# A change to a kernel

A Trainium2 kernel in raw Bass. Each change is traced through the code before it is run; then its result is given, and at the end why.

## The inputs

From the reference program:

~~~python
D_MODEL = 1024
BATCH = 1
SEQ = 256
DEPTH = 2
D_MIX = D_MODEL
W_GROUP = D_MIX // 4
HEAD_DIM = 64
ROT_DIM = HEAD_DIM // 4
ROPE_THETA = 500000.0
Q_BLOCK = 128
EPS = 1e-6
DSA_HEADS = W_GROUP // HEAD_DIM
IDX_HEADS = 8
IDX_DIM = 32
IDX_ROT = IDX_DIM // 4
DSA_TOPK = 256
NSA_HEADS = W_GROUP // HEAD_DIM
CMP_LEN = 32
CMP_STRIDE = 16
SLC_BLOCK = 64
SLC_TOPN = 16
WINDOW = 512
CONV_WIDTH = 3
POOL_GROUPS = 4
POOL_WINDOWS = (2, 4, 8, 16)
POOL_CH = W_GROUP // POOL_GROUPS
D_IN = sum(w for _, w in IN_SPLITS)
take_rows = jax.vmap(lambda a, i: a[i])
GRID_W = 64
CTX_LEN = 256
D_FF = 2816
GLA_HEADS = 4
GLA_DK = 64
GLA_DV = 128
GLA_QK = GLA_HEADS * GLA_DK
GLA_V = GLA_HEADS * GLA_DV
GLA_RANK = 16
GLA_TAU = 16.0
GLA_CHUNK = 64
MLA_HEADS = 4
MLA_D_NOPE = 128
MLA_D_ROPE = 64
MLA_D_V = 128
MLA_D_CQ = 384
MLA_D_CKV = 128
MLA_SCALE = (MLA_D_NOPE + MLA_D_ROPE) ** -0.5
NA_HEADS = 16
NA_HEAD_DIM = 64
NA_KH = 8
NA_KW = 16
ROPE_BASE = 10000.0
N_EVEN = (DEPTH + 1) // 2
def setup_inputs(seed=0):
    out = dict(first_inputs(seed))
    for name, value in second_inputs(seed + 1).items():
        if name != "x":
            out[name + "_2"] = value
    return out
def setup_inputs(seed=0):
    import zlib
    import numpy as np
    out = dict(_drawn_inputs(seed))
    spreads = {}
    factors = {'pe_cmp': 8.0,
     'gla_wg2_b_2': 2.948,
     'gla_norm_g_2': 8.0,
     'mla_q_norm_g_2': 8.0,
     'mla_kv_norm_g_2': 8.0,
     'na_rpb_2': 5.028}
    for name, (base, spread) in spreads.items():
        noise = np.random.default_rng([zlib.crc32(name.encode()), seed]).standard_normal(out[name].shape)
        drawn = base * np.exp(spread * noise) if base else spread * noise
        out[name] = __import__('jax').numpy.asarray(drawn.astype(out[name].dtype))
    for name, factor in factors.items():
        out[name] = (out[name] * factor).astype(out[name].dtype)
    return out
~~~

## The kernel

This version passes the check below. Parts that the changes do not touch are left out, as marked.

~~~python
from contextlib import ExitStack
import numpy as np
import concourse.bass as bass
from concourse import mybir
F32 = mybir.dt.float32
F32R = mybir.dt.float32r
ALU = mybir.AluOpType
ACT = mybir.ActivationFunctionType
AX = mybir.AxisListType.X
P = 128
D = 1024
KT = D // P
T = 256
DEPTH = 2
# ... lines 15 to 18 left out
ALPHA = (2 * DEPTH) ** 0.25
# ... lines 20 to 32 left out
GROUP = 12
ADA_N = 6
def layer_plan():
# ... lines 36 to 40 left out
    after, j = {}, 0
    for u in range(-1, 6):
        after[u] = []
        for _ in range(ADA_AT.get(u, 0)):
# ... lines 45 to 53 left out
def stage_table():
    runs = []
    for l in range(DEPTH):
        runs.append((f"layer{l}", len(PLAN), SLAB))
    for l in range(DEPTH):
# ... lines 59 to 67 left out
START, SIZE, KIND = {}, [], []
for _name, _n, _f in RUNS:
    START[_name] = len(SIZE)
    SIZE += [{"vb": KT * 148}.get(_name, _f)] * _n
    KIND += [kind for kind, _ in PLAN] if _name.startswith("layer") else ["dense"] * _n
for _l in range(DEPTH):
# ... lines 74 to 82 left out
FIRSTS = [START[n] for n in ("ffi100", "even", "ffi200", "ffi110", "odd", "ffi210")]
# ... lines 84 to 112 left out
CONST, CONST_N = columns([("ident", P), ("ones", P), ("permA", P), ("permI", P), ("permM", P), ("pairsum", GROUP)])
C1, C1_N = columns([("ropeA", 2 * T), ("ropeI", 2 * T), ("ropeC", 32), ("tri", T), ("cmpm", 32), ("invc", 2 * T)])
C2, C2_N = columns([("ropeM", 2 * T), ("gmask", 2 * P), ("reset", 2 * T)])
VEC, VEC_N = columns([("norm", DEPTH * KT), ("fnorm", KT), ("conv", DEPTH * 6), ("pscale", DEPTH * 2), ("pe", DEPTH * 32),
                      ("adab", DEPTH * 72), ("c", 2 * KT), ("bg", 4), ("gnorm", 1), ("qnorm", 3), ("kvnorm", 1)])
SML, SML_N = columns([("poolw", DEPTH * 2 * P), ("wg2", 2 * P)])
class Idx:
    def __init__(self, base, reg=None):
        self.base, self.reg = base, reg
    def __add__(self, n):
        return Idx(self.base + n, self.reg)
    @property
    def slot(self):
        return BANKED[self.base] % RING
    @property
    def turn(self):
        return BANKED[self.base] // RING
    @property
    def lent(self):
        return self.base - BANKED[self.base]
    @property
    def d(self):
        return BANKED[self.base]
    @property
    def par(self):
        return self.d % 2
    def count(self, per_group, at_zero):
        return at_zero if self.reg is None else self.reg * per_group + at_zero
def build(nc, a):
    ctx = ExitStack()
    sems = {}
    def sig(name):
        if name not in sems:
            sems[name] = ctx.enter_context(nc.semaphore(name))
        return sems[name]
    with ctx:
        base = [(nc.sbuf_base + 63) // 64 * 64]
        limit = nc.sbuf_usable_end
        def fixed(name, shape, dt=F32):
            n = int(np.prod(shape[1:])) * 4
            t = nc.alloc_sbuf_tensor_at(name, shape, dt, offset=base[0])
            base[0] += (n + 31) // 32 * 32
            return t
        raw_at = base[0]
        raw = fixed("raw", [P, RING, SLAB])
        rest = nc.alloc_sbuf_tensor_at("rest", [P, RING, SLAB], F32R, offset=raw_at)
        wh = fixed("wh", [P, RING, SLAB], F32R)
        x_at = base[0]
        X = fixed("X", [P, KT, 2 * T])
        xh = fixed("xh", [P, KT, 2 * T], F32R)
        xl = fixed("xl", [P, KT, 2 * T], F32R)
# ... lines 164 to 170 stand in the diff
        tiny = fixed("tiny", [P, 144])
        tiny2 = fixed("tiny2", [P, T])
        one = fixed("one", [P, 1])
        arena0 = base[0]
        ends = {}
        def phase(spec):
            out, o = {}, arena0
            for name, shape, *dt in spec:
                n = (int(np.prod(shape[1:])) * 4 + 31) // 32 * 32
                out[name] = nc.alloc_sbuf_tensor_at(name, shape, dt[0] if dt else F32, offset=o)
                o += n
                ends[name] = o
            assert o <= limit, (spec[0][0], o - limit)
            return out
        def cst(name, tab=None, at=None):
            at, tab = at or CONST, tab or const
            o, n = at[name]
            return tab[:, o:o + n]
        def vcol(name, i, n=1):
            o, _ = VEC[name]
            return vec[:, o + i:o + i + n]
        ident, ones = cst("ident"), cst("ones")
        PS = ctx.enter_context(nc.psum_tensor("PS", [P, 8, 512], F32))
        slab_full = [sig(f"slab_full{s}") for s in range(RING)]
        lent_full = [sig(f"lent_full{s}") for s in range(LENT_RING)]
        hi_done, slab_used = sig("hi_done"), sig("slab_used")
        lo_done = {"dve": sig("lo_done_dve")}
        drained = [sig("drained_even"), sig("drained_odd")]
        chunk_full = [sig(f"chunk_full{s}") for s in range(CHUNK_RING)]
        chunk_used, cond_in, cond_ready = sig("chunk_used"), sig("cond_in"), sig("cond_ready")
        vec_in, const_in, acts_in, acts2_in = sig("vec_in"), sig("const_in"), sig("acts_in"), sig("acts2_in")
        out_stored = sig("out_stored")
        dve_step, act_step = sig("dve_step"), sig("act_step")
        b1 = phase([("CZ", [P, KT, 64]), ("TR", [P, 512]), ("c1", [P, C1_N]), ("MIX", [P, 8, T]), ("SM", [P, 4, 2, T]),
                    ("QK", [P, 7, T]), ("QI", [P, 3, T]), ("PT", [P, 2, 2, 512]), ("AB", [P, P + T]), ("CC", [P, 2, T]), ("CX", [P, 2, T]), ("CB", [P, 2, T]),
                    ("DU", [P, 2, 16 + T]), ("SG", [P, 8, T]), ("VT", [P, 2, T]), ("VW", [P, 2, 148]),
                    ("KC", [P, 2, 16]), ("VC", [16, P]), ("UP", [P, 2, 2 + T]), ("W2", [P, 2, 16 + T])])
# ... lines 208 to 213 stand in the diff
                    ("OA", [P, 4, 2 * T])])
        ml = phase([("c2_", [P, C2_N]), ("PR", [P, 4, 512]), ("LK_", [P, 2, 2 * T]),
                    ("PTM", [P, 4, 512]), ("CQ_", [P, 4, 2 * T]),
                    ("RS_", [P, 4, 2 * T]), ("SQ_", [P, 4, 2 * T]), ("QN", [P, 4, 2 * T]),
                    ("QR", [P, 2, 2 * T]), ("KN", [P, 4, 2 * T]), ("VM", [P, 4, 512])])
        od = phase([("nmask", [P, 64]), ("RPB", [P, 16, 7, 64]), ("NQ", [P, 8, T]), ("NK", [P, 8, 2 * T]),
                    ("NV", [P, 4, 1024]), ("NP", [P, 4, 512]), ("NPT", [P, 4, 512])])
        def turns_of(name):
            n = next(r[1] for r in RUNS if r[0] == name)
            turns = (n - (START[name] + n == NSLABS)) // 4
            return turns if turns >= 2 else 0
        def runs_of(eng, name, step):
            s0, n = START[name], dict((r[0], r[1]) for r in RUNS)[name]
            turns = turns_of(name)
            if turns:
                with eng.Fori(0, turns) as it:
                    for u in range(4):
                        step(Idx(s0 + u, it), it * 4 + u)
            for k in range(4 * turns, n):
                step(Idx(s0 + k), k)
        def steps_of(name, step):
            for k in range(dict((r[0], r[1]) for r in RUNS)[name]):
                step(Idx(START[name] + k), k)
        def width(i, after):
            turns = 1
            if i.reg is not None:
                turns = next(turns_of(name) for name, n, _ in RUNS if START[name] <= i.base < START[name] + n)
# ... lines 241 to 260 left out
        def act_ahead(act, i):
            n = 0 if i.base - 1 in FIRSTS else 2 if i.base in FIRSTS else next_split(i)
            if n:
                split_hi(act, i + n, width(i, n))
        def dve_ahead(dve, i):
            n = 0 if i.base - 1 in FIRSTS else 2 if i.base in FIRSTS else next_split(i)
# ... lines 267 to 271 left out
        def slab_begin(pe, i):
            wait_split(pe, i)
            if i.d >= 2:
                pe.wait_ge(drained[i.par], i.count(2, i.d // 2))
# ... lines 276 to 342 left out
            dve.reciprocal(out, out).then_inc(ready, 1)
        def act_root(act, out):
            roots["act"] += 1
            act.wait_ge(on["var_ready"], roots["act"])
            act.activation(out, out, ACT.Sqrt).then_inc(on["root_done"], 1)
        def bc(ap, n):
            return ap.unsqueeze(1).broadcast_to([ap.shape[0], n, ap.shape[1]])
        def bl(ap, n):
            return ap.unsqueeze(len(ap.shape)).broadcast_to(list(ap.shape) + [n])
        UNITS = ["SW", "C", "A0", "S1", "W1", "A1"]
        UN = len(UNITS)
        CTX_PARTS = ((0, 1, 2), (3, 4, 5), (6, 7))
        CZ, TR, c1 = b1["CZ"], b1["TR"], b1["c1"]
        SMF = b1["SM"][:, :, :, :].rearrange("p a b c -> p (a b c)")
        CXF = b1["CX"][:, :, :].rearrange("p c t -> p (c t)")
        BLK = b1["PT"][:, 0, 0, :].rearrange("p (v n j) -> p v n j", v=2, n=16)
        ccol = lambda name: cst(name, c1, C1)
        PTC = [b1[n][:, 0:2, :].rearrange("p a t -> p (a t)") for n in ("QI", "CB")]
        SEGS = {"A0": 4, "SW": 8, "C": 8, "S1": 4, "W1": 4, "A1": 4}
        KEYS = {"A0": P, "SW": P, "C": NCMP, "S1": T, "W1": T, "A1": T}
        AL = nc.alloc_sbuf_tensor_at("AL", [P, 1024], F32, offset=ends["CX"] - 4 * T * 4)
        SM3 = [b1["SM"][:, 0:2, :, :].rearrange("p a b c -> p (a b c)"), b1["SM"][:, 2:4, :, :].rearrange("p a b c -> p (a b c)"), AL[:, :]]
        def score_banks(u):
            return (4, 0)[u % 2]
        def segments(u):
# ... lines 368 to 374 stand in the diff
                    ln_sum z_out z_in z_ln ge_in ge_done kq_ready kd_t kdt_done att_out att_masked u_out s_ready og_out oa_done
                    gq_sum gq_sq mg_hi mg_lo mg_ready cq_sq cq_sum cq_ready cq_hi cq_lo qk2_ready rm_out c2_in c3_in qkv_ready""".split()
        on = {n: sig(n) for n in names}
        block = ctx.enter_context(nc.Block())
        STAGE_OF = {base: m for m, steps in CHUNK_STEPS.items() for base, _ in steps}
        ADA = ff["SQ"][:, :, :].rearrange("p (s a) n -> p s (a n)", s=CHUNK_RING)
        CBR = ff["CBR"]
        @block.sync
        def _(sp):
            def load_chunks(base):
                for n in CHUNKS_OF.get(base, ()):
                    m = STAGE_OF[base]
                    if n in (0, CHUNKS_END[0], CHUNKS_END[2]):
                        sp.wait_ge(on["xm_lo"], KT * (m + 1))
                    if n >= CHUNK_RING:
                        sp.wait_ge(chunk_used, n - CHUNK_RING + 1)
                    sp.dma_start(ADA[:, n % CHUNK_RING, :], a["adat"][n]).then_inc(chunk_full[n % CHUNK_RING], 16)
            sp.dma_start(X[:, KT // 2:, 0:T], a["x"][:, KT // 2:, :]).then_inc(acts2_in, 16)
            for name, n, f in RUNS:
                def load(i, k, name=name):
                    if KIND[i.base] in WHOLE:
                        if i.lent >= LENT_RING:
                            sp.wait_ge(slab_used, LENT[i.lent - LENT_RING] + 1)
                        sp.dma_start(lent[i.lent % LENT_RING], a[name][k].rearrange("p (k n) -> p k n", k=KT))\
                            .then_inc(lent_full[i.lent % LENT_RING], 16)
# ... lines 400 to 404 left out
                    src = a[name][bass.ds(k, 1)].rearrange("a p n -> p (a n)") if i.reg is not None else a[name][k]
                    f = SIZE[i.base]
                    sp.dma_start(raw[:, i.slot, 0:f], src[:, 0:f]).then_inc(slab_full[i.slot], 16)
                if name.startswith("layer"):
                    for k in LOAD_ORDER:
                        load(Idx(START[name] + k), k)
                        if START[name] + k == 0:
                            sp.dma_start(const[:, :], a["const"]).then_inc(const_in, 16)
# ... lines 413 to 418 left out
            sp.wait_ge(on["x_chunk"], KT * 7)
# ... lines 420 to 453 left out
        def act_modulate(act, m):
            for k in range(KT):
                act.wait_ge(on["x_chunk"], KT * m + k + 1)
# ... lines 457 to 470 left out
        def dve_modulate(dve, m, norm, centre=None):
            n = WIDTH[m - 1] if m else T
            def take_rest(k):
                if k == 0:
                    dve.wait_ge(on["v_done"], m + 1)
# ... lines 476 to 478 left out
            for k in range(KT):
                norm(k).then_inc(on["x_chunk"], 1)
                if m < 6:
                    if k:
                        take_rest(k - 1)
                    if m and k == 2:
                        split_lo(dve, Idx(FIRSTS[m] + 1), SIZE[FIRSTS[m] + 1])
                if centre is not None and k + 2 < KT:
                    centre(k + 2)
                if m < 6 and k == 0:
                    dve.wait_ge(on["x_chunk"], KT * m + 1)
                    for cols, scale, shift in modulations(m):
                        mm = dve.tensor_scalar(SQ[:, k, cols], X[:, k, cols], scale(k), shift(k), ALU.mult, ALU.add)
                    mm.then_inc(on["v_done"], 1)
            if m < 6:
                take_rest(KT - 1)
        def last_pair(eng, i):
            for par in range(2):
                last = i.d - (i.d - par) % 2
                eng.wait_ge(drained[par], last // 2 + 1)
        def add_residual(dve, m, l, j, i, k, bank, inc):
# ... lines 500 to 505 left out
                mm = dve.scalar_tensor_tensor(out=xk, in0=PS[:, bank, br * T:(br + 1) * T], scalar=g, in1=xk,
                                              op0=ALU.mult, op1=ALU.add)
            if inc:
                mm.then_inc(drained[i.par], 1)
            return mm
        def act_squares(act, m, i, chunks):
            n = WIDTH[m]
            if m in CHUNKS_END:
                act.wait_ge(chunk_used, CHUNKS_END[m])
            late = [slice(k, k + 1) for k in range(chunks.start, chunks.stop)] if chunks.stop == KT else [chunks]
            for part in late:
                if part.stop < chunks.stop:
                    act.wait_ge(on["x6_ready"], 1 if m == 1 else 2)
                else:
                    act.wait_ge(drained[i.par], i.d // 2 + 1)
                act.activation(SQ[:, part, 0:n], X[:, part, 0:n], ACT.Square).then_inc(on["ln_sq"], 1)
        def pool_stats(pool, ch, m, slabs):
            n = WIDTH[m]
            for s, (i, chunks) in enumerate(slabs[:-1]):
                for j, (src, sem, count) in enumerate(((X, drained[i.par], i.d // 2 + 1), (SQ, on["ln_sq"], SQUARES[m] + s + 1))):
                    pool.wait_ge(sem, count)
                    for k in range(chunks.start, chunks.stop):
                        if k == 0:
                            continue
                        ins = pool.tensor_tensor(NRM[:, j, 0:n], src[:, 0, 0:n] if k == 1 else NRM[:, j, 0:n], src[:, k, 0:n], ALU.add)
                        if k < EARLY[m] - 1:
# ... lines 532 to 539 stand in the diff
                    mm = pe.matmul(PS[:, 5 + 2 * j, t:t + 1], NRM[:, j, t * P:(t + 1) * P], ones[:, 0:1], start=True, stop=True)
                mm.then_inc(on["ln_sum"], 1)
            for bank, at in ((4, 120), (6, 128)):
                pe.wait_ge(on["row_ready"], 2 * m + (1 if bank == 4 else 2))
                for t in range(n // P):
# ... lines 545 to 550 stand in the diff
                dve.wait_ge(drained[i.par], i.d // 2 + 1)
            else:
                dve.wait_ge(on["x6_ready"], 1 if m == 1 else 2)
            for j in range(2):
                if j:
                    dve.wait_ge(on["ln_sq"], SQUARES[m + 1] - 7 + k)
                if k == 7 and m in (1, 4):
                    dve.wait_ge(on["ln_sixth"], 2 * (1 if m == 1 else 2) - 1 + j)
                mm = dve.tensor_tensor(NRM[:, j, 0:n], NRM[:, j, 0:n], (X, SQ)[j][:, k, 0:n], ALU.add)
                mm.then_inc(on["ln_all" if k == 7 else "ln_sixth"], 1)
        def post_norm(dve, ch, m):
            n, nt = WIDTH[m], WIDTH[m] // P
            mu, mu2, var = (tiny[:, o:o + nt] for o in (120, 124, 128))
            def centre(k):
                dve.tensor_tensor(X[:, k, 0:n], X[:, k, 0:n], PS[:, 4, 0:n], ALU.subtract).then_inc(on["x_centred"], 1)
            dve.wait_ge(on["ln_in"], 2 * m + 2)
            i, chunks = last_slabs(m)[-1]
            for k in range(chunks.stop - 1, chunks.stop):
                sum_late(dve, m, k)
            dve.wait_ge(on["ln_sum"], 2 * m + 1)
            dve.tensor_scalar(mu, PS[:, 5, 0:nt], 1.0 / D, None, ALU.mult).then_inc(on["row_ready"], 1)
            dve.wait_ge(on["row_ready"], 2 * m + 1)
            ch.after(dve.tensor_tensor(mu2, mu, mu, ALU.mult))
            dve.wait_ge(on["ln_sum"], 2 * m + 2)
            ch.after(dve.scalar_tensor_tensor(out=var, in0=PS[:, 7, 0:nt], scalar=1.0 / D, in1=mu2, op0=ALU.mult, op1=ALU.subtract))
# ... lines 576 to 592 left out
        def act_ffn(act, m):
            l, f, j, n = FFN_STAGES[m]
            act_modulate(act, m)
            for half in range(2):
                def gate(i, k):
                    if i.base not in FIRSTS:
# ... lines 599 to 601 left out
                    if i.base in FIRSTS:
                        act_ahead(act, i)
                    if i.base - 2 in FIRSTS:
# ... lines 605 to 614 left out
        def act_end(act, m):
            act_root(act, tiny[:, 128:128 + WIDTH[m] // P])
            if m < 5:
                split_hi(act, Idx(FIRSTS[m + 1] + 1), SIZE[FIRSTS[m + 1] + 1])
        def pe_ffn(pe, m):
            l, f, j, n = FFN_STAGES[m]
            dense_pair(pe, Idx(FIRSTS[m]), n if m else T, KT * m)
            for k in range(2, FH):
                dense(pe, Idx(FIRSTS[m] + k), 2, KT, xh, xl, 0, n)
# ... lines 624 to 650 left out
        def dve_ffn(dve, ch, m):
            l, f, j, n = FFN_STAGES[m]
            for half in range(2):
                h0 = hidden_before(m, half)
                def hidden(i, k):
                    if i.base not in FIRSTS:
# ... lines 657 to 659 left out
                    dve.tensor_tensor(hf, SI[:, i.par, 0:n], PS[:, 2 * i.par + 1, 0:n], ALU.mult)\
                        .then_inc(drained[i.par], 1)
                    dve.wait_ge(drained[i.par], i.count(2, i.d // 2 + 1))
# ... lines 663 to 670 left out
                    if i.base in FIRSTS:
# ... lines 672 to 692 left out
        def pe_mla(pe, last):
# ... lines 694 to 730 left out
            pe.wait_ge(drained[1 - last.par], (last.d - 1) // 2 + 1)
            scores(0)
            pe.wait_ge(drained[last.par], last.d // 2 + 1)
# ... lines 734 to 813 left out
        def act_even(act, ch):
            act.wait_ge(on["x_chunk"], KT + 1)
# ... lines 816 to 836 left out
            for k in range(9):
# ... lines 838 to 843 left out
                if k == 5:
                    act.wait_ge(drained[1 - i.par], (i.d - 1) // 2 + 1)
# ... lines 846 to 853 left out
                if k >= 7:
                    act.wait_ge(slab_used, i.base + 1)
                    act.activation(ev["RS"][:, 2 * (k - 7):2 * (k - 7) + 2, :], banks(i, 2 * T), ACT.Silu)\
                        .then_inc(drained[i.par], 1)
# ... lines 858 to 867 left out
            for k in range(7):
# ... lines 869 to 873 left out
                if k >= 3:
# ... lines 875 to 880 left out
                    mm.then_inc(drained[i.par], 1)
# ... lines 882 to 890 left out
        def pe_even(pe):
            s0 = START["even"]
            def gate_inputs(d):
                o, _ = SML["wg2"]
# ... lines 895 to 904 left out
            for k in range(9):
# ... lines 906 to 912 left out
                if k == 3:
                    pe.wait_ge(drained[1 - i.par], (i.d - 1) // 2 + 1)
# ... lines 915 to 1010 left out
        def dve_even(dve, ch):
# ... lines 1012 to 1051 left out
            for k in range(9):
                i = Idx(s0 + k)
                dve_ahead(dve, i)
                if k < 7:
# ... lines 1056 to 1065 left out
                    mm.then_inc(drained[i.par], 1)
# ... lines 1067 to 1126 left out
            for k in range(7):
# ... lines 1128 to 1130 left out
                if k < 3:
                    dve.wait_ge(slab_used, i.base + 1)
                    dve.tensor_copy(QN[:, 2 * k:2 * k + 2, :] if k < 2 else ml["QR"][:, :, :], banks(i, 2 * T)).then_inc(drained[i.par], 1)
# ... lines 1134 to 1175 left out
        def pe_pairs(pe, last):
# ... lines 1177 to 1203 left out
            pe.wait_ge(drained[1 - last.par], (last.d - 1) // 2 + 1)
            scores(0)
            pe.wait_ge(drained[last.par], last.d // 2 + 1)
# ... lines 1207 to 1271 left out
        def act_odd(act, ch):
            act.wait_ge(on["x_chunk"], 4 * KT + 1)
# ... lines 1274 to 1276 left out
            for k in range(12):
# ... lines 1278 to 1281 left out
                if k >= 10:
                    act.wait_ge(slab_used, i.base + 1)
                    act.activation(od["NV"][:, :, 256 * (k - 8):256 * (k - 7)], banks(i, 512).rearrange("p a (b n) -> p (a b) n", b=2),
                                   ACT.Copy).then_inc(drained[i.par], 1)
# ... lines 1286 to 1299 left out
        def dve_odd(dve, ch):
            for k in range(12):
# ... lines 1302 to 1307 left out
                    mm = dve.tensor_copy(od["NK"][:, 2 * k:2 * k + 2, :], banks(i, 2 * T))
                elif k < 8:
                    mm = dve.tensor_scalar(od["NQ"][:, 2 * (k - 4):2 * (k - 4) + 2, :], banks(i, T), -(HD ** -0.5), None, ALU.mult)
                else:
                    mm = dve.tensor_copy(od["NV"][:, :, 256 * (k - 8):256 * (k - 7)],
                                         banks(i, 512).rearrange("p a (b n) -> p (a b) n", b=2))
                mm.then_inc(drained[i.par], 1)
                if k == 7:
                    dve.wait_ge(on["c3_in"], 32)
                    rp = od["RPB"][:, :, :, :].rearrange("p h d c -> p (h d) c")
                    dve.tensor_tensor(rp, bc(od["nmask"][:, :], 112), rp, ALU.subtract).then_inc(on["qkv_ready"], 1)
                    dve.wait_ge(on["qkv_ready"], 1)
            dve_pairs(dve, ch)
            dve_out(dve, ch, 4, 1, "oout")
        def scalar_block2(act, ch):
            for m in range(6):
                act_ffn(act, m) if m in FFN_STAGES else (act_even if m == 1 else act_odd)(act, ch)
        def tensor_block2(pe):
            for m in range(6):
                pe_ffn(pe, m) if m in FFN_STAGES else (pe_even if m == 1 else pe_odd)(pe)
        def vector_block2(dve, ch):
            for m in range(6):
                dve_ffn(dve, ch, m) if m in FFN_STAGES else (dve_even if m == 1 else dve_odd)(dve, ch)
        @block.gpsimd
        def _(pool):
# ... lines 1333 to 1338 stand in the diff
            def sum_squares(n):
                for k in range(1, 6):
                    pool.wait_ge(on["sq_ready"], 4 * n + k // 2 + 1)
                    ins = pool.tensor_tensor(tiny2[:, :], M[:, 0, :] if k == 1 else tiny2[:, :], M[:, k, :], ALU.add)
                    ch.after(ins) if k < 5 else ins.then_inc(on["rms_in"], 1)
            for l in range(DEPTH):
                s0 = START[f"layer{l}"]
                if l:
                    sum_squares(l)
                def copied(k):
                    d = BANKED[s0 + PLAN.index(("in", k))]
                    pool.wait_ge(drained[d % 2], d // 2 + 1)
                if l == 0:
                    pool.wait_ge(hi_done, 1)
                    pool.tensor_tensor(k_half(low(Idx(0)), 1), k_half(raw[:, 0, :], 1), k_half(high(Idx(0)), 1).bitcast(F32), ALU.subtract)\
                        .then_inc(on["first_lo"], 1)
                    pool.wait_ge(vec_in, 16)
                    pool.wait_ge(on["late_in"], 2 * 16)
                copied(8)
                copied(9)
                ch.after(pool.tensor_tensor(UP[:, :, 2:], b1["CC"][:, :, :], b1["CX"][:, :, :], ALU.mult))
                tap = b1["CX"]
                for c in range(2):
                    y = M[:, 4 + c, :]
                    ch.after(pool.tensor_scalar(y, UP[:, c, 0:T], vcol("conv", l * 6 + c), None, ALU.mult))
# ... lines 1364 to 1381 left out
                pool.tensor_tensor(M[:, 4:6, :], M[:, 4:6, :], b1["CB"][:, :, :], ALU.mult).then_inc(on["conv_done"], 1)
# ... lines 1383 to 1386 left out
        def _(act):
# ... lines 1388 to 1401 left out
            def turned(l, u):
# ... lines 1403 to 1405 left out
                if UNITS[u] == "C":
                    act.wait_ge(on["conv_done"], l + 1)
                    for blk in range(2):
                        m = act.activation(PTC[blk][0:NCMP, :], PS[0:NCMP, 2 + blk, :], ACT.Copy)
                elif UNITS[u] == "A0":
                    m = act.activation(b1["PT"][:, u % 2, 0, :], PS[:, 2, :], ACT.Copy)
                else:
                    m = act.activation(b1["PT"][:, u % 2, :, :], PS[:, 2:4, :], ACT.Copy)
                m.then_inc(on["pt_copied"], 1)
            def block1(l):
# ... lines 1416 to 1432 left out
                def ada_step(pos, a_):
                    if l == DEPTH - 1 and a_ == ADA_N - 1:
                        act.wait_ge(slab_used, s0 + pos + 1)
                        act.activation(TR[:, :], PS[:, 7, :], ACT.Copy).then_inc(on["tr_ready"], 1)
                for pos, (kind, k) in enumerate(PLAN[:UNITS_AT]):
# ... lines 1438 to 1441 left out
                    if l == 0 and k == 1:
                        act.dma_start(c1[:, :], a["c1"]).then_inc(on["late_in"], 16)
                        act.dma_start(sml[:, :], a["sml"]).then_inc(on["late_in"], 16)
                        act.dma_start(CBR[:, :, :], a["cond"].rearrange("p (b n) -> p b n", b=2)).then_inc(cond_in, 16)
                    if l == 0 and k == 12:
                        o = VEC["c"][0]
                        act.wait_ge(vec_in, 16)
                        act.wait_ge(on["cz_zero"], 1)
# ... lines 1450 to 1463 left out
                    if k in (2, 6, 8, 9, 10, 11):
# ... lines 1465 to 1467 left out
                        dst, src = {6: (b1["VT"], bank(i)), 2: (b1["VW"], bank(i)[:, :, 0:148]), 8: (b1["CC"], bank(i)),
                                    9: (b1["CX"], bank(i)), 10: (b1["DU"][:, :, 16:16 + T], bank(i)), 11: (b1["CB"], bank(i))}[k]
                        act.activation(dst[:, :, :], src, ACT.Copy).then_inc(drained[i.par], 1)
                    if k == 14:
                        softmax_exp(l, 0)
                    if k >= 12:
                        act.wait_ge(slab_used, i.base + 1)
                        act.activation(b1["SG"][:, 2 * (k - 12):2 * (k - 12) + 2, :], bank(i), ACT.Silu)\
                            .then_inc(drained[i.par], 1)
# ... lines 1477 to 1479 left out
                for u in range(UN):
                    turned(l, u)
                    if u == 4:
# ... lines 1483 to 1487 left out
                        if l == DEPTH - 1:
                            act.wait_ge(slab_used, LENT[-1] + 1)
                            act.dma_start(X[:, :, T:2 * T], a["ctx"]).then_inc(on["ctx_in"], 16)
                    if u + 2 < UN:
                        softmax_exp(l, u + 2)
                    if u == 1:
                        act.wait_ge(on["mix_rest"], l + 1)
# ... lines 1495 to 1500 left out
                for k in range(4):
                    i = Idx(s0 + PLAN.index(("out", k)))
                    act_ahead(act, i)
                    if l == DEPTH - 1 and k < 3:
                        if k == 0:
                            act.wait_ge(on["ctx_in"], 16)
# ... lines 1507 to 1511 left out
                    act.wait_ge(drained[i.par], i.d // 2 + 1)
                    squares(k)
            for l in range(DEPTH):
                block1(l)
            split_hi(act, Idx(FIRSTS[0] + 1), SIZE[FIRSTS[0] + 1])
            act_root(act, tiny[:, 120:122])
            scalar_block2(act, ch)
        def turn_group(pe):
            pe.wait_ge(on["tr_ready"], 1)
            o, _ = CONST["pairsum"]
            for c in range(4):
                m = pe.matmul(PS[:, 7, GROUP * c:GROUP * (c + 1)], TR[:, c * P:(c + 1) * P], const[:, o:o + GROUP],
                              start=True, stop=True)
            m.then_inc(on["mod_cols"], 1)
        def ada_slab(pe, l, pos, j):
            i = Idx(START[f"layer{l}"] + pos)
            row = 2 * j
            slab_ = lent[i.lent % LENT_RING]
            if l == 0 and j == 0:
                pe.wait_ge(on["sc_ready"], 1)
            pe.wait_ge(lent_full[i.lent % LENT_RING], 16 * (i.lent // LENT_RING + 1))
            for e in range(2):
                for q in range(4):
                    k = 2 * q + e
                    m = pe.matmul(PS[32 * q:32 * q + 32, 7, l * 256:l * 256 + 256], CZ[:, k, 32 - row:64 - row],
                                  slab_[:, k, :], start=row == 0 and e == 0, stop=j == ADA_N - 1 and e == 1)
            m.then_inc(slab_used, 1)
        @block.tensor
        def _(pe):
            pe.wait_ge(on["one_set"], 1)
            def sum_squares(n):
                parts = (b1["MIX"][:, 0, :], b1["MIX"][:, 1, :]) if n == 0 else (tiny2[:, :], b1["MIX"][:, 6, :], b1["MIX"][:, 7, :])
                for j, part in enumerate(parts):
                    if n == 0:
                        pe.wait_ge(on["sq_folded"], 1)
# ... lines 1547 to 1552 stand in the diff
                m.then_inc(on["rms_sum"], 1)
            def root_rows(n):
                if n == 0:
                    pe.wait_ge(const_in, 16)
                pe.wait_ge(on["rstd_ready"], n + 1)
                for t in range(2):
                    m = pe.matmul(PS[:, 6, t * P:(t + 1) * P], tiny[:, 120 + t:121 + t].broadcast_to([P, P]), ident, start=True, stop=True)
                m.then_inc(on["rms_rows"], 1)
            def first_slab(i, l):
                slab_begin(pe, i)
                for k in range(KT):
                    pe.wait_ge(on["xl_written"], KT * l + k + 1)
                    if l == 0 and k == KT // 2:
                        pe.wait_ge(on["first_lo"], 1)
                    for c in range(2):
                        o = (c * KT + k) * P
                        for j, (w, x) in enumerate(((high(i), xh), (high(i), xl), (low(i), xh))):
                            m = pe.matmul(PS[:, i.par, c * T:(c + 1) * T], w[:, o:o + P], x[:, k, 0:T],
                                          start=k == 0 and c == 0 and j == 0, stop=k == KT - 1 and j == 2, skip_group_check=True)
                m.then_inc(slab_used, 1)
            def second_slab(i):
                for c in range(2):
                    if c == 0:
                        pe.wait_ge(on["half_lo"], 1)
                    else:
                        wait_split(pe, i)
# ... lines 1579 to 1602 left out
            def turn(l, u):
# ... lines 1604 to 1607 left out
                for j in range(1 if kind == "A0" else 2):
                    for g in range(4):
                        if kind == "SW":
                            src = s[:, (g // 2) * 4 + 2 * j + g % 2, :]
                        elif kind == "C":
                            src = s[:, 2 * g + j, :]
                        else:
                            src = s[:, g, j * P:(j + 1) * P]
                        m = pe.transpose(PS[0:NCMP if kind == "C" else P, 2 + j, g * P:(g + 1) * P], src, ident)
                m.then_inc(on["pt_ready"], 1)
            def output(l, u):
# ... lines 1619 to 1623 left out
                A, S, W, C = (lambda j, r: b1["VT"][:, j, r]), (lambda j, r: b1["VT"][:, j, P + r.start:P + r.stop]), \
                    (lambda j, r: b1["VW"][:, j, r]), (lambda j, r: b1["VC"][0:NCMP, r])
                pt = lambda j, r: b1["PT"][:, u % 2, j, 4 * r.start:4 * r.stop]
                ptc = lambda j, r: PTC[j][0:NCMP, 4 * r.start:4 * r.stop]
                parts = [[(S, 0, pt, 0), (W, 0, pt, 1)], [(C, 0, ptc, 0)], [(A, 0, pt, 0)], [(C, 0, ptc, 1), (S, 0, pt, 0), (S, 1, pt, 1)],
                         [(W, 0, pt, 0), (W, 1, pt, 1)], [(A, 0, pt, 0), (A, 1, pt, 1)]][u]
                for n, (v, j, t, b) in enumerate(parts):
                    for par in range(2):
                        r = slice(par * HD, par * HD + HD)
                        m = pe.matmul(PS[r, 4 if u == 5 else 6, 0:T], v(j, r), t(b, r), start=n == 0 and u not in (1, 4),
                                      stop=n == len(parts) - 1 and u not in (0, 3))
                m.then_inc(on["pv_done"], 1)
            def compress(l, i):
                pe.wait_ge(on["roped"], 2 * l + 2)
                pe.wait_ge(on["blk_ready"], l + 1)
                pe.wait_ge(lent_full[i.lent % LENT_RING], 16 * (i.lent // LENT_RING + 1))
                for j in range(16):
                    m = pe.matmul(PS[:, 2, 0:32], lent[i.lent % LENT_RING][:, j // 2, (j % 2) * P:(j % 2) * P + P],
                                  BLK[:, :, :, j], start=j == 0, stop=j == 15)
                m.then_inc(slab_used, 1)
            def token_one(pe, i, n):
                slab_begin(pe, i)
                for tt in range(2):
                    for k in range(KT):
                        for j, (x, w) in enumerate(((xh, high(i)), (xh, low(i)), (xl, high(i)))):
                            m = pe.matmul(PS[:, i.par, tt * 256:tt * 256 + n], x[:, k, tt * P:(tt + 1) * P],
# ... lines 1650 to 1657 stand in the diff
                    i = Idx(s0 + pos)
                    if kind == "cmp":
                        compress(l, i)
                        continue
                    if k == 2 or k == 6:
                        token_one(pe, i, 256 if k == 6 else 148)
                    elif k == 0:
                        first_slab(i, l)
                    elif k == 1 and l == 0:
                        second_slab(i)
                    else:
                        dense_one(pe, i, 1 if k == 7 else 2)
                    if k == 2:
                        for par in range(2):
                            pe.wait_ge(drained[par], (i.d - 2 + par) // 2 + 1)
                        pe.matmul(PS[:, 2, :], perm[0], b1["QI"][:, 0:2, :], start=True, stop=True)
                        pe.matmul(PS[:, 3, 0:T], perm[0], b1["QI"][:, 2, :], start=True, stop=True).then_inc(on["perms_done"], 1)
                    if k == 7:
                        pe.wait_ge(drained[1 - i.par], (i.d - 3) // 2 + 1)
                        pe.wait_ge(drained[i.par], (i.d - 2) // 2 + 1)
                        pe.wait_ge(on["idx_relu"], 2 * l + 2)
                        for j in range(3):
                            pe.matmul(PS[:, 2 + j, :], perm[1], b1["QK"][:, 2 * j:2 * j + 2, :], start=True, stop=True)
                        pe.matmul(PS[:, 5, 0:T], perm[1], b1["QK"][:, 6, :], start=True, stop=True).then_inc(on["perms_done"], 1)
                    if k + 1 in IDX_AT:
                        blk = IDX_AT.index(k + 1)
# ... lines 1684 to 1692 left out
                    if k == 14:
                        pe.wait_ge(on["kc_raw"], l + 1)
# ... lines 1695 to 1701 left out
                pe.wait_ge(on["late_in"], 2 * 16)
                pe.wait_ge(on["pool_in"], l + 1)
                for c in range(2):
                    o, _ = SML["poolw"]
# ... lines 1706 to 1711 left out
                for u in range(UN):
# ... lines 1713 to 1719 left out
                    if l == DEPTH - 1 and u == 4:
# ... lines 1721 to 1735 left out
            for l in range(DEPTH):
                block1(l)
            pe.wait_ge(on["ctx_lo"], 3)
            i = Idx(FIRSTS[0])
            slab_begin(pe, i)
            context_half(pe, i, 0)
            sum_squares(DEPTH)
            pe.wait_ge(drained[1], i.d // 2)
            context_half(pe, i, 1)
            root_rows(DEPTH)
# ... lines 1746 to 1750 left out
        def _(dve):
# ... lines 1752 to 1757 left out
            def soft1(l, u):
# ... lines 1759 to 1764 left out
                src = PS[:, b:b + 2, :].rearrange("p a (g k) -> p (a g) k", k=P if kind in ("SW", "C") else T)[:, :, 0:n]
                nm = tiny[:, 8 * (u % 2):8 * (u % 2) + SEGS[kind]]
                if kind == "C":
                    for blk in range(2):
                        m = dve.scalar_tensor_tensor(out=s.rearrange("p (g b) k -> p b g k", b=2)[:, blk, :, :],
                                                     in0=src.rearrange("p (g b) k -> p b g k", b=2)[:, blk, :, :], scalar=HD ** -0.5,
                                                     in1=bc(ccol("cmpm")[:, 16 * blk:16 * blk + NCMP], 4), op0=ALU.mult, op1=ALU.add)
                    ch.after(m)
                else:
                    bias = {"A0": b1["AB"][:, 0:P], "A1": b1["AB"][:, P:], "SW": ccol("tri")[:, P:2 * P]}.get(kind, ccol("tri"))
                    if kind != "SW":
                        for g in range(SEGS[kind]):
                            m = dve.tensor_tensor_reduce(out=s[:, g, :], in0=src[:, g, :], in1=bias, scale=HD ** -0.5, scalar=-3e38,
# ... lines 1778 to 1781 left out
                    ch.after(dve.scalar_tensor_tensor(out=s, in0=src, scalar=HD ** -0.5, in1=bc(bias, SEGS[kind]),
# ... lines 1783 to 1841 left out
            def rope(l, j):
# ... lines 1843 to 1845 left out
                src = PS[:, 2:4, :] if j == 0 else PS[:, 2:6, :]
                src = src.rearrange("p a b -> p (a b)")[:, 0:nch * T].rearrange("p (c t) -> p c t", t=T)
                dve.tensor_tensor(src, src, bc(cs[:, T:2 * T], nch), ALU.mult)
                ch.after(dve.tensor_tensor(t[:, :, :], t[:, :, :], bc(cs[:, 0:T], nch), ALU.mult))
                dve.tensor_tensor(t[:, :, :], t[:, :, :], src, ALU.add).then_inc(on["roped"], 1)
# ... lines 1851 to 1861 left out
            def block1(l):
# ... lines 1863 to 1878 left out
                def scaled_lo(k):
                    dve.wait_ge(on["rms_out"], KT * l + k + 1)
                    dve.wait_ge(on["xm_written"], KT * l + k + 1)
                    dve.tensor_tensor(xl[:, k, 0:T], M[:, k, :], xh[:, k, 0:T].bitcast(F32), ALU.subtract)\
                        .then_inc(on["xl_written"], 1)
# ... lines 1884 to 1895 left out
                def mod_group():
                    dve.wait_ge(on["mod_cols"], 1)
# ... lines 1898 to 1900 left out
                    src = PS[:, 7, 0:4 * GROUP].rearrange("p (q c s b) -> p q s c b", q=2, c=2, b=2)
                    for half in range(2):
                        m = dve.tensor_tensor(out[:, half, :, :, :], src[:, half, :, :, :],
# ... lines 1904 to 1907 left out
                for pos, (kind, k) in enumerate(PLAN[:UNITS_AT]):
# ... lines 1909 to 1912 left out
                    if k == 3:
                        if l == 0:
                            dve.wait_ge(on["late_in"], 2 * 16)
# ... lines 1916 to 1934 left out
                    if k in (0, 1, 3, 4, 5, 7):
                        m.then_inc(drained[i.par], 1)
                    if k == 3:
                        dve.wait_ge(drained[1 - i.par], (i.d - 1) // 2 + 1)
# ... lines 1939 to 1957 left out
                    if k == 13:
# ... lines 1959 to 1963 left out
                        m.then_inc(on["kc_raw"], 1)
                        dve.wait_ge(on["kc_raw"], l + 1)
# ... lines 1966 to 1970 left out
                dve.wait_ge(drained[i.par], i.d // 2 + 1)
# ... lines 1972 to 1978 left out
                dve.wait_ge(on["conv_done"], l + 1)
                soft1(l, 2)
                dve.tensor_tensor(M[:, 4:6, :], M[:, 4:6, :], b1["SG"][:, 4:6, :], ALU.mult).then_inc(on["mix_rest"], 1)
# ... lines 1982 to 1995 left out
                if l == DEPTH - 1:
                    mod_group()
                    dve.wait_ge(on["mod_final"], 1)
                for k in range(4):
                    i = Idx(s0 + PLAN.index(("out", k)))
                    dve_ahead(dve, i)
                    if l == DEPTH - 1 and k < 3:
                        part = CTX_PARTS[k]
                        both = slice(part[0], part[-1] + 1)
                        if k == 0:
                            dve.wait_ge(on["ctx_in"], 16)
# ... lines 2007 to 2015 left out
                    m.then_inc(drained[i.par], 1)
                for par in range(2):
                    last = i.d - (i.d - par) % 2
                    dve.wait_ge(drained[par], last // 2 + 1)
            for l in range(DEPTH):
                block1(l)
            split_lo(dve, Idx(FIRSTS[0] + 1), SIZE[FIRSTS[0] + 1])
# ... lines 2023 to 2060 left out
def constants():
# ... lines 2062 to 2066 left out
    cc, sc_, _ = rope_tables(ang(np.arange(16) * 16 + 31, inv(500000.0, 8)), 64, 16)
# ... lines 2068 to 2073 left out
    const = np.concatenate([np.eye(P), np.ones((P, P)), pa, pi, pm, pairsum], 1)
# ... lines 2075 to 2086 left out
    out = {"const": const, "c1": c1, "c2": c2, "nmask": nmask}
    assert const.shape[1] == CONST_N and c1.shape[1] == C1_N and c2.shape[1] == C2_N
    return {n: np.ascontiguousarray(v, dtype=np.float32) for n, v in out.items()}
def pack(x, norm_w, w_in, w_out, conv_w, pe_cmp, w_cmp_k, w_cmp_v, pool_w, pool_scale, final_norm_w,
# ... lines 2091 to 2101 left out
    for l in range(DEPTH):
# ... lines 2103 to 2118 left out
    for l in range(DEPTH):
# ... lines 2120 to 2146 left out
    cols_of = [by_feature(norm_w), by_feature(final_norm_w), by_feature(conv_w), by_feature(pool_scale),
               np.concatenate([np.concatenate([pe_cmp[l].T, pe_cmp[l].T], 0) for l in range(DEPTH)], 1),
# ... lines 2149 to 2152 left out
    pw = np.zeros((P, DEPTH, 2, P), pool_w.dtype)
    for l in range(DEPTH):
# ... lines 2155 to 2173 left out
~~~

## The check

Each version is built for the chip and then run in the instruction-level simulator with its race detector on. The run must end, and the outputs must be finite and agree with the reference within bounds. A version can fail by a data race, a semaphore race, a deadlock, NaN or inf, wrong values, a read of memory that it has not written, or a refusal by the build. The simulator fills memory that was never written with NaN and refuses most reads of bytes that still belong to an earlier tile.

## Change 1, to the kernel above

~~~diff
--- before.py
+++ after.py
@@ -164,7 +164,9 @@
         lent = [nc.alloc_sbuf_tensor_at(f"lent{n}", [P, KT, 2 * T], F32, offset=x_at + n * KT * 2 * T * 4)[:, :, T:2 * T]
                 for n in range(LENT_RING)]
         AM = [nc.alloc_sbuf_tensor_at(f"AM{d}", [P, 4, 2 * T], F32, offset=x_at + (1 + d) * KT * 2 * T * 4) for d in range(2)]
+        const_at = base[0]
         const = fixed("const", [P, CONST_N])
+        const_r = nc.alloc_sbuf_tensor_at("const_r", [P, 512], F32R, offset=const_at)
         vec = fixed("vec", [P, VEC_N])
         sml = fixed("sml", [P, SML_N])
         mod = fixed("mod", [P, DEPTH, 9, KT, 2])
@@ -208,6 +210,7 @@
         ff = phase([("HH", [P, FH, 2 * T], F32R), ("HL", [P, FH, 2 * T], F32R), ("SQ", [P, KT, 2 * T]),
                     ("HF", [P, 2, 2 * T]), ("SI", [P, 2, 2 * T]), ("NRM", [P, 4, 2 * T]), ("CBR", [P, 2, D])])
         assert ends["W2"] <= ends["NRM"]
+        zero_r = nc.alloc_sbuf_tensor_at("zero_r", [P, 512], F32R, offset=ends["PT"] - 4 * 512 * 4)
         ev = phase([("c2", [P, C2_N]), ("Q", [P, 2, 2 * T]), ("K", [P, 2, 2 * T]), ("LK", [P, 2, 2 * T]),
                     ("V", [P, 4, 512]), ("CQ", [P, 4, 2 * T]), ("RS", [P, 4, 2 * T]),
                     ("W", [P, 12, 2 * T]), ("KDT", [P, 2, 4, P]), ("S", [P, 8, 2, P]),
@@ -368,7 +371,7 @@
             n = KEYS[UNITS[u]]
             w = 16 if UNITS[u] == "C" else n
             return SM3[u % 3][:, 0:SEGS[UNITS[u]] * w].rearrange("p (g k) -> p g k", k=w)[:, :, 0:n]
-        names = """xl_written mix_rest x_chunk v_done cz_zero tr_ready mod_cols late_in ctx_in kc_raw conv_done
+        names = """pt_zero xl_written mix_rest x_chunk v_done cz_zero tr_ready mod_cols late_in ctx_in kc_raw conv_done
                     sq_ready sq_folded one_set rstd_ready rms_rows first_hi first_lo half_lo rms_in rms_out xm_written perms_done roped blk_ready idx_scores_out idx_relu idx_used scores_out
                     soft_max exp_done p_ready pt_ready pt_copied pv_done o_taken pool_in pool_out var_ready root_done mixh_done x6_ready half_out x_centred row_ready row_out ln_all ln_sixth v_act cq_rstd cq_rows gq_rstd gq_rows qk_ready qb_ready rk_out gq_read m_max m_soft m_exp m_norm m_tr m_copy m_pv m_hi m_lo n_max n_soft n_exp n_norm n_tr n_copy n_pv n_hi n_lo ctx_hi ctx_lo
                     mixl_done gates_e kc_ready rms_sum sc_ready mod_final xm_hi xm_lo x_scaled gate_act h_hi h_lo ln_sq ln_in
@@ -532,8 +535,15 @@
                             ch.after(ins)
                         else:
                             ins.then_inc(on["ln_in"], 1)
+        def fill(pe, bank_, src, n):
+            for _ in range(n):
+                pe.matmul(PS[:, bank_, :], src[:, 0:P], src[:, :], start=True, stop=True)
         def pe_sums(pe, m):
             n = WIDTH[m]
+            if m < 5:
+                nxt = Idx(FIRSTS[m + 1])
+                pe.wait_ge(drained[nxt.par], nxt.d // 2)
+                fill(pe, 2 * nxt.par, const_r, 6 if n > T else 8)
             for j in range(2):
                 pe.wait_ge(on["ln_all"], 2 * m + j + 1)
                 for t in range(n // P):
@@ -545,6 +555,8 @@
                     mm = pe.matmul(PS[:, bank, t * P:(t + 1) * P], tiny[:, at + t:at + t + 1].broadcast_to([P, P]), ident,
                                    start=True, stop=True)
                 mm.then_inc(on["row_out"], 1)
+            if m < 5:
+                fill(pe, 2 * nxt.par, const_r, 12 if n > T else 7)
         def sum_late(dve, m, k):
             n, (i, _) = WIDTH[m], last_slabs(m)[-1]
             if k == 7:
@@ -1333,6 +1345,7 @@
             ch = Chain(pool, sig("pool_step"))
             M, W2, DU, UP = b1["MIX"], b1["W2"], b1["DU"], b1["UP"]
             pool.memset(one[:, :], 1.0).then_inc(on["one_set"], 1)
+            pool.memset(b1["PT"][:, 0, 0, :], 0.0).then_inc(on["pt_zero"], 1)
             pool.memset(CZ[:, :, :], 0.0).then_inc(on["cz_zero"], 1)
             pool.memset(DU[:, :, 0:16], 0.0)
             ch.after(pool.memset(UP[:, :, 0:2], 0.0))
@@ -1547,6 +1560,8 @@
                     elif j == 0:
                         pe.wait_ge(on["rms_in"], n)
                     else:
+                        if n < DEPTH and j == 1:
+                            fill(pe, 2, const_r, 4)
                         pe.wait_ge(on["sq_ready"], 4 * n + 4)
                     for t in range(2):
                         m = pe.matmul(PS[:, 4 + t, 0:1], part[:, t * P:(t + 1) * P], one[:, :], start=j == 0, stop=j == len(parts) - 1)
@@ -1650,8 +1665,13 @@
                                           w[:, k * n:(k + 1) * n], start=k == 0 and j == 0, stop=k == KT - 1 and j == 2)
                 m.then_inc(slab_used, 1)
             def block1(l):
+                if l == 0:
+                    pe.wait_ge(on["pt_zero"], 1)
+                    fill(pe, 2, zero_r, 22)
                 sum_squares(l)
+                fill(pe, 2, const_r if l else zero_r, 2)
                 root_rows(l)
+                fill(pe, 2, const_r, 5 if l else 8)
                 s0 = START[f"layer{l}"]
                 perm = (cst("permI"), cst("permA"))
                 for pos, (kind, k) in enumerate(PLAN[:UNITS_AT]):
~~~

### Trace

1. The hunks in order.
 - `const_at`, `const_r`: F32R `[P, 512]` view over the start of `const`.
 - `zero_r`: F32R `[P, 512]` at `ends["PT"] - 8192`.
 - `names`: adds semaphore `pt_zero`.
 - `fill`: n matmuls, `[P, 128]` stationary, 512 moving columns, into one bank.
 - `pe_sums`: a wait on `drained[nxt.par]`, then 6 or 8 fills into bank `2 * nxt.par`; a second batch of 12 or 7 after the rows.
 - Pool: memset of `PT[:, 0, 0, :]`, increments `pt_zero`.
 - PE `sum_squares`: 4 fills of bank 2 in the last branch.
 - PE `block1`: 22 `zero_r` fills for l = 0, 2 fills between sums and rows, 5 or 8 after the rows.

2. Extents. `const` has 5*128 + 12 = 652 columns, so 512 fit inside it. `PT` is `[P, 2, 2, 512]`, 2048 floats, 8192 bytes, already a multiple of 32, so `ends["PT"] - 4*512*4` is its first byte. `zero_r` is therefore exactly `PT[:, 0, 0, :]`, all 512 columns of which the memset covers. Neither view moves `base[0]` or a phase offset, so no space is consumed.

3. Operand legality. Both matmul operands are F32R SBUF, the output is F32 `[128, 512]`, one 2 KiB bank, within the one-bank limit that the Trainium skill's PSUM page gives. Start partitions are 0. Is it a trouble that the bytes were written through F32 names, by DMA and memset? The values are 0, 1 or other finite constants, and no one reads the product. Whether the builder demands an F32R writer is not something the Trainium skill says; the kernel already overlays F32R `rest` on F32 `raw`, but there the F32R bytes are rewritten under that type. This remains a residual risk, without a printed line that makes it a failure.

4. First reads of `const_r`. For l = 0, does any fill read it before the DMA lands? In `sum_squares(0)` the branch `if n == 0` takes both j, so the new `else` fills do not run. Next comes `const_r if l else zero_r`, which is `zero_r`. Then `root_rows(0)` executes `pe.wait_ge(const_in, 16)`, and only after it come the 8 `const_r` fills. The 16 is the full count of a single DMA on that semaphore. That wait closes it for all later uses, since the DMA is the only write of `const` shown.

5. First reads of `zero_r`. PE waits `pt_zero` >= 1; the pool memset is the sole increment and depends on nothing. No deadlock is possible, as only the `one` memset sits in front. The increment is attached to the memset itself.

6. Later writes of those bytes: could somebody overwrite `PT[:, 0, 0, :]` while the 24 `zero_r` matmuls read it? `BLK` lies on these bytes, and `act.activation(b1["PT"]...)` writes them in `turned`. The ACT copies follow `pt_ready`, which PE increments long after. `compress` waits `roped` 2l+2 and `blk_ready`; the data placed in `BLK` comes from projections whose matmuls are issued after the fills, and the tensor engine page states that matmuls complete in program order. The `BLK` writer lines are left out, including any early padding write on DVE or ACT. The pool prologue in the diff shows no such write. On printed lines the order holds.

7. Does the early memset meet a DMA in the arena? `CBR` is loaded by ACT at k = 1, but `assert ends["W2"] <= ends["NRM"]` puts `CBR` above everything in `b1`. `ADA` chunks wait on `xm_lo`. No overlap in time.

8. Bank 2 in layer 0: nothing precedes it on that bank. The first other writer is the `perm` matmul at k == 2, same engine, `start=True`. `rope` reads bank 2 only after `perms_done`. Sums go to banks 4 and 5, rows to 6, so no fill clears bits of an open group.

9. Bank 2 in layer 1. Parts number 3 for n = 1; j = 0 waits `rms_in` 1, j = 1 runs 4 fills and then waits `sq_ready` 8, j = 2 skips the fills. The accumulating columns are in banks 4 and 5, open across these fills, but `first_mm` clears only the bank it writes, so they survive. Who last read bank 2? The ACT copy for u = 5, `PS[:, 2:4, :]`, increments `pt_copied`; the P·V matmul for u = 5 consumes that copy's output, so PE has to have waited for it. The wait stands in left-out lines 1619 to 1623, yet it is needed by the old data flow too. Output slabs use banks 0 and 1. For n = 2 the condition `n < DEPTH` is false.

10. `pe_sums` waits. `FIRSTS` has six entries, m goes up to 4, so m + 1 <= 5 is in range. For nxt.d = 2q the earlier slab of this parity is d = 2q - 2, whose drain brings the count to (2q-2)//2 + 1 = q = `nxt.d // 2`. For nxt.d = 2q + 1 the predecessor is 2q - 1, bringing q, again `nxt.d // 2`. This is the same formula as in `slab_begin`. The last slab of stage m has the other parity, so DVE may still be reading the other bank pair while PE fills: `2 * par` and `2 * par + 1` are disjoint for the two parities.

11. Could that earlier wait deadlock? The drain of the last-but-one slab comes from DVE's residual add, before DVE enters `post_norm`, and needs no result of `pe_sums`. Then `ln_all` is reached as before. The count is monotone, so late increments do no harm.

12. Second batch in `pe_sums`. It follows the `row_out` increment on the same PE, into the same bank 0 or 2. DVE's `centre` reads bank 4, the statistics banks 5 and 7, none touched. The next `dense_pair` starts that bank afresh. For the attention stages m = 1 and 4, output slabs again come in between, so reads of banks 0 to 3 by softmax or copies are behind the drains; the exact output code is left out.

13. Semaphores: the listed names come to about 120, plus rings and others, under the 256 on the core, of which some are reserved. `pt_zero` has one producer and one wait, so it is unambiguous.

14. Weighing. No printed line yields a race, hang, or changed value; the fills write banks that the next group restarts. The riskiest new access is the bank `2 * nxt.par` fill beside DVE's draining, closed by `pe.wait_ge(drained[nxt.par], nxt.d // 2)`. The builder's view of F32R bytes written as F32 and unseen early `BLK` writes leave some doubt. The forecast is a pass.

Verdict before the run: it passes the check (chance of passing: 79 in 100).

### Result

The version read memory that it had not written, or went out of bounds.

~~~text
RuntimeError: Attempt to read data for sbuf tensor zero_r_95 (id: 52) accessed memory that's potentially conflicting with
  - PT_75 (line 182, 
~~~

## Trying a fix

The message, cut after "(line 182, ", says that a read through `zero_r_95` meets bytes that belong to `PT_75`. `zero_r` is a second allocation at `ends["PT"] - 8192`, the first byte of `PT`. The pool writes there through `b1["PT"][:, 0, 0, :]`; nothing ever writes through `zero_r`. Waiting for `pt_zero` orders the memset before the 22 fills but leaves the bytes with `PT`, so `fill(pe, 2, zero_r, 22)` is refused. The line that allocates `zero_r` set this off. `const_r` repeats the slip: the DMA writes `const`, and the fills read another allocation. The repair tried here reads each range through its owner while keeping F32R operands. A bitcast access pattern does so; rewriting `const` through `const_r` would turn its F32 readers into the refused ones.

~~~diff
--- before.py
+++ after.py
@@ -165,7 +165,6 @@
                 for n in range(LENT_RING)]
         AM = [nc.alloc_sbuf_tensor_at(f"AM{d}", [P, 4, 2 * T], F32, offset=x_at + (1 + d) * KT * 2 * T * 4) for d in range(2)]
-        const_at = base[0]
         const = fixed("const", [P, CONST_N])
-        const_r = nc.alloc_sbuf_tensor_at("const_r", [P, 512], F32R, offset=const_at)
+        const_r = const[:, 0:512].bitcast(F32R)
         vec = fixed("vec", [P, VEC_N])
         sml = fixed("sml", [P, SML_N])
@@ -211,5 +210,5 @@
                     ("HF", [P, 2, 2 * T]), ("SI", [P, 2, 2 * T]), ("NRM", [P, 4, 2 * T]), ("CBR", [P, 2, D])])
         assert ends["W2"] <= ends["NRM"]
-        zero_r = nc.alloc_sbuf_tensor_at("zero_r", [P, 512], F32R, offset=ends["PT"] - 4 * 512 * 4)
+        zero_r = b1["PT"][:, 0, 0, :].bitcast(F32R)
         ev = phase([("c2", [P, C2_N]), ("Q", [P, 2, 2 * T]), ("K", [P, 2, 2 * T]), ("LK", [P, 2, 2 * T]),
                     ("V", [P, 4, 512]), ("CQ", [P, 4, 2 * T]), ("RS", [P, 4, 2 * T]),
~~~

Both fill sources become patterns on the tensors that the memset and the DMA wrote, so no read crosses to another owner. `pt_zero` and `const_in` still order the first reads, and addresses and sizes stay as they were. The kernel already bitcasts F32R slices to F32; the reverse direction is new. The main risk is a build that wants F32R matmul operands produced by an F32R write. A bank race in the fills that the first error hid is a smaller one. Chance of passing: 66 in 100.

The patched version was refused by the build.

~~~text
DOES NOT COMPILE: [INTERNAL_ERROR] [NCC_INLA001] Unhandled exception with message: === BIR verification failed ===
Reason: Instruction output is consumed by FP32r matmult I-3185 but is not rounded to FP32r
Instruction: I-1436
Opcode: Activation
Instruction Source: (Activation: I-1436)Source Kernel "kernel:"File "kernel.py",line 1425
Output index: 0
Argument AP:
Access Pattern: [[2048,128],[1,1024]]
Offset: 0
Memory Location: {PT_74}@SB<0,178944>(128x8192)#Internal DebugInfo: <PT_74||[128, 2, 2, 512]>
[cut]
~~~

### A second try, on top of the first

The run shows that the first patch fell short: the build refused it, so the simulator says nothing about the ownership fault. The verifier requires that the output it names, as consumed by an FP32r matmul, be rounded to FP32r. It names the memory location `PT_74` and an Activation at offset 0 that writes 1024 elements, the shape of the `b1["PT"][:, u % 2, :, :]` copy in `turned`. The bitcast tied the `zero_r` fills to that F32 tensor, and so to its F32 writers. `const` would meet the same rule, since its DMA is F32. Owner and reader must agree in tensor and in type. The fill product is never read, so F32 fills over the owners' own slices satisfy both. Their moving operand is cut to `P` columns so that the wider type does not lengthen each fill unduly.

~~~diff
--- before.py
+++ after.py
@@ -166,5 +166,5 @@
         AM = [nc.alloc_sbuf_tensor_at(f"AM{d}", [P, 4, 2 * T], F32, offset=x_at + (1 + d) * KT * 2 * T * 4) for d in range(2)]
         const = fixed("const", [P, CONST_N])
-        const_r = const[:, 0:512].bitcast(F32R)
+        const_r = const[:, 0:512]
         vec = fixed("vec", [P, VEC_N])
         sml = fixed("sml", [P, SML_N])
@@ -210,5 +210,5 @@
                     ("HF", [P, 2, 2 * T]), ("SI", [P, 2, 2 * T]), ("NRM", [P, 4, 2 * T]), ("CBR", [P, 2, D])])
         assert ends["W2"] <= ends["NRM"]
-        zero_r = b1["PT"][:, 0, 0, :].bitcast(F32R)
+        zero_r = b1["PT"][:, 0, 0, :]
         ev = phase([("c2", [P, C2_N]), ("Q", [P, 2, 2 * T]), ("K", [P, 2, 2 * T]), ("LK", [P, 2, 2 * T]),
                     ("V", [P, 4, 512]), ("CQ", [P, 4, 2 * T]), ("RS", [P, 4, 2 * T]),
@@ -537,5 +537,5 @@
         def fill(pe, bank_, src, n):
             for _ in range(n):
-                pe.matmul(PS[:, bank_, :], src[:, 0:P], src[:, :], start=True, stop=True)
+                pe.matmul(PS[:, bank_, 0:P], src[:, 0:P], src[:, 0:P], start=True, stop=True)
         def pe_sums(pe, m):
             n = WIDTH[m]
~~~

No F32R operand is left in a fill, so the rounding rule no longer applies, and every read goes through the tensor that was written. F32 matmuls over `const` and `PT` already stand in the kernel. The fills write a part of the same banks behind the same waits, and each group there starts afresh. What remains is a race that the two earlier errors hid, in bank 2 before layer 1 or in the second batch of `pe_sums`. Chance of passing: 80 in 100.

The patched version passed the check.

The pass confirms F32 reads through `const` and `PT`, ordered by the unchanged waits; the patched version was not run on a chip. It removes the second handle that the simulator refused and leaves no F32R operand in a fill. The `zero_r` fills still read the bytes of `PT` behind the same wait, so for the first fault the patch satisfies the ownership check and removes no hazard shown for a chip. It gives up F32R and 384 of the 512 moving columns, a cut that neither message asked for. "the wider type" is wrong: F32 and F32R both take 4 bytes here. "Owner and reader must agree in tensor and in type" is too strict: the kernel reads F32R `xh` as F32 through a bitcast and passes. What the build demanded here is that the Activation output in `PT_74` be rounded to FP32r. The `const` half was not tested alone.

## Why change 1 failed

The deciding rule comes from the check and the first message: most reads, these matmul reads among them, must find bytes written under the tensor that they read, and equal addresses do not suffice. Before the change there were no fills, and no printed line read bytes written as `const` or `PT` through another allocation. Tensors of the later phases share the arena with `PT`, which is allowed as long as each reads what was written under its own name.

The second rule comes from the build. An Activation output in a tensor that an FP32r matmul reads must be rounded to FP32r. A bitcast changes the type of the read and leaves the F32 writers as they were. No printed instruction writes through the separate handles, and the first message does not report this rule.

A chip would probably not be harmed by the first fault: the code orders read after memset by semaphore, the bytes are zeros, and no printed line reads a fill product before a later `start=True` group restarts its bank. How a matmul reads, as F32R, bytes written as F32 was not run on a chip.

The trace in hindsight. Step 5 fell short: its order holds, but it did not settle whether the read is allowed. Under "First reads of `zero_r`" it tested only that "PE waits `pt_zero` >= 1" and took the memset of `PT` as the write of `zero_r`. Order and address were checked, the name was not.

Step 4 made the same assumption for `const_r`: "the only write of `const` shown" settles the order of the bytes, but not the ownership for a tensor with another name.

Step 3 came close twice. It observed that with `rest` over `raw` "the F32R bytes are rewritten under that type", then left the difference as a doubt about the builder. The first run turned on ownership: no printed instruction has `zero_r` or `const_r` as its output. The second run turned on the doubt itself, which was sound: once the bitcast tied the fills to `PT`, the build did demand rounded operands.

Step 14 is false where it calls the fill of bank `2 * nxt.par` the riskiest new access: the read that was refused is of `zero_r` in SBUF. Its forecast of a pass was false too. Steps 8 to 11 on banks and drains are consistent with the patched version, which keeps those waits.

To carry over. When a change adds a second tensor handle over existing SBUF bytes, find an instruction that writes through that handle before its first read. A semaphore and matching addresses do not satisfy this simulator's ownership check. If a tensor feeds an F32R matmul, check as well that the Activations that write it output F32R: where they do not, a bitcast on the reader does not satisfy the build.
